# Transformer encoder block with local attention, convolution branch and MLP

A Trainium2 kernel in Tile, and a series of changes to it. Each change is traced through the code, then its result is given.

The kernel normalises the tokens, forms queries, keys and values from weights split into fp16 high and low parts, and runs attention over 64 steps of pair `p`, block `i` and head `e`. One loop over `k` pipelines those steps by fixed lags: logits go to "s" banks, the Vector and Scalar engines form probabilities, `at_turn` transposes them by DMA into `PT`, `at_pv` accumulates a half of four blocks in an "o" bank, and `at_out` copies that bank over the used queries in `QD`. The same loop issues the convolution matmuls through `emit` and resumes weight preparation through `tick`. Gated branches, the output projection and the two MLP layers follow, several of the products being formed by a seven-product scheme. The code enters `tc.manual_schedule()`; the traces follow the order in which it writes its instructions, and semaphores derived from each tile's accesses order the engines and the reuse of slots.

## The inputs

The reference program's inputs, by name, type and shape:

~~~text
x: float32 [1, 1024, 1024]
norm1_g: float32 [1, 1024]
w_in: float32 [1, 1024, 5120]
q_norm_g: float32 [1, 64]
k_norm_g: float32 [1, 64]
rpb: float32 [1, 8, 15, 31]
conv_w: float32 [1, 3, 512]
w_attn_branch: float32 [1, 512, 1024]
w_conv_branch: float32 [1, 512, 1024]
w_o: float32 [1, 1024, 1024]
norm2_g: float32 [1, 1024]
w_mlp_in: float32 [1, 1024, 4096]
w_mlp_out: float32 [1, 4096, 1024]
~~~

## The kernel

This version passes the check below. Parts that the changes do not touch are left out, as marked.

~~~python
from contextlib import ExitStack
from itertools import islice
import numpy as np
import concourse.bass as bass
import concourse.tile as tile
from concourse import mybir
from concourse._compat import with_exitstack
F32 = mybir.dt.float32
F16 = mybir.dt.float16
BF16 = mybir.dt.bfloat16
I32 = mybir.dt.int32
AF = mybir.ActivationFunctionType
OP = mybir.AluOpType
AX = mybir.AxisListType.X
D = 1024
S = 1024
H = 8
HD = 64
FF = 4096
EPS = 1e-6
NEG = -1e30
EXP = 0x7F800000
def plan():
    def block(w, groups, per=2, tiles=8, first=0):
        return [(w, first + k, per, groups) for k in range(0, tiles, per)]
# ... lines 26 to 41 left out
def encoder_block(ctx: ExitStack, tc: tile.TileContext, x, weights, cols, gqk, rel, masks, out):
    nc = tc.nc
    V, A, G, T, SP = nc.vector, nc.scalar, nc.gpsimd, nc.tensor, nc.sync
    base = ctx.enter_context(tc.tile_pool(name="base", bufs=1))
    rawp = ctx.enter_context(tc.tile_pool(name="rawp", bufs=5))
    wsp = ctx.enter_context(tc.tile_pool(name="wsp", bufs=2))
    dram = ctx.enter_context(tc.tile_pool(name="dram", bufs=1, space=bass.MemoryType.DRAM))
    psum = ctx.enter_context(tc.tile_pool(name="psum", bufs=2, space=bass.MemoryType.PSUM))
    ctx.enter_context(tc.manual_schedule())
    banks = {"d": 3, "s": 3, "o": 2}
    def bank(tag):
        return psum.tile([128, 512], F32, name="ps_" + tag, tag=tag, bufs=banks[tag])
    def bank16(tag):
        return psum.tile([128, 1024], F16, name="ps16_" + tag, tag=tag, bufs=banks[tag])
    rc = [0]
    def anybank():
        rc[0] += 1
        return bank("dsodsods"[rc[0] % 8])
    sc = base.tile([128, 512], F32, name="sc")
    sci = sc.bitcast(I32)
    area = {"keep": [0, 0, 144], "prep": [144, 144, 240], "tmp": [240, 240, 512]}
    def cols_of(kind, n):
        a = area[kind]
        if a[1] + n > a[2]:
            assert kind != "keep"
            a[1] = a[0]
        a[1] += n
        return slice(a[1] - n, a[1])
    def keep(n=1):
        return cols_of("keep", n)
    def tmp(n=1):
        return cols_of("tmp", n)
    def at(c, i, n=1):
        return slice(c.start + i, c.start + i + n)
    def mul(a, b, out=None):
        out = out or tmp(a.stop - a.start)
        V.tensor_tensor(sc[:, out], sc[:, a], sc[:, b], op=OP.mult)
        return out
# ... lines 80 to 89 left out
    WAIT = "w"
    def advance(g):
        try:
            return next(g) or True
        except StopIteration:
            return False
    def step(n=1):
        for _ in range(n):
            for g in list(fg):
                if not advance(g):
                    fg.remove(g)
    def tick(n=1):
        for _ in range(n):
            i = 0
            while i < len(bg):
                r = advance(bg[i])
                if not r:
                    bg.pop(i)
                elif r == WAIT and side[0]:
                    i += 1
                else:
                    break
    def drain():
        while fg:
            step()
    def flush():
        forced[0] = True
        while bg:
            tick()
            step()
        forced[0] = False
    late, units, forced, side = [], [0], [False], [False]
    work = [0]
    def apart(mark, n=3, of=units):
        while of[0] < mark + n and not forced[0]:
            yield WAIT
    def built(*chs):
        forced[0] = True
        while not all(ch.split for ch in chs):
            tick()
            step()
        forced[0] = False
    ones, turn = base.tile([128, 132], BF16, name="ones"), [0]
    V.memset(ones, 1.0)
    def ones_col():
        turn[0] = (turn[0] + 1) % 4
        return ones[:, 128 + turn[0]:129 + turn[0]]
    def all_sum(a, out, bk, floor, lag=1):
        T.matmul(bk[:, 0:1], ones[:, 0:128], a, start=True, stop=True)
        yield
        yield from apart(units[0], lag)
        V.tensor_scalar(sc[:, out], bk[:, 0:1], floor, None, op0=OP.max)
        yield
# ... lines 143 to 155 left out
    def settle():
        while late:
            late.pop(0)()
    wpool = {"ws": wsp}
    loads, loaded, done, vhome = [], [0], [0], []
    def load_into(t, ch, p):
        m = ch.widths[p][0] * ch.widths[p][1]
        SP.dma_start(t, bass.AP(tensor=weights.tensor, offset=weights.offset + ch.offs[p], ap=[[m, 128], [1, m]]))
    def load_upto(n):
        while loaded[0] < min(n, len(loads)):
            ch, p = loads[loaded[0]]
            loaded[0] += 1
            t = rawp.tile([128, 1024], F32, name="raw")
            load_into(t[:, :ch.widths[p][0] * ch.widths[p][1]], ch, p)
            ch.raw.append(t)
    class Chunk:
        def __init__(self, kind, widths, tag, rows, half, more):
            self.kind, self.bank = kind, {"V": "o", "Q": "o", "K": "s", "C": "d"}.get(kind)
            self.tag, self.rows, self.widths, self.more = tag, rows, widths, more
            self.offs = []
            self.raw, self.ready, self.half, self.pool = [], more > 0, half, () if half is None else (1,)
            self.split = False
        def prep(self):
# ... lines 179 to 183 left out
            if self.kind in "QKCG":
                self.parts = wsp.tile([128, 2, tot], F16, name="w16_ws", tag="ws")
# ... lines 186 to 194 left out
                yield from apart(units[0], 2 if self.kind == "Q" else 3)
                yield from all_sum(c, b, bank(self.bank) if self.bank else anybank(), 1e-36)
                yield from pow2_half(b, 14, s, self.inv, more=self.more)
            else:
# ... lines 199 to 204 left out
            if self.half is not None:
                if not self.half:
                    vhome.append(wsp.tile([128, 2, 2, tot], F16, name="w16_v", tag="ws"))
                self.parts = vhome[0][:, self.half]
            elif self.kind not in "QKCG":
                self.parts = wpool[self.tag].tile([128, 2, tot], F16, name="w16_" + self.tag, tag=self.tag)
# ... lines 211 to 217 left out
            for it in todo + [None]:
                if prev:
                    p, parts, f = prev
                    for o, m, c in parts:
                        hi, lo = (self.parts[:, w, f + o:f + o + m] for w in range(2))
                        if p in self.pool:
                            G.tensor_tensor(lo, scaled[p][:, o:o + m], hi, op=OP.subtract)
                        else:
# ... lines 226 to 229 left out
                if it:
                    p, parts, f = it
                    if p in self.pool:
                        scaled[p] = w1p.tile([128, 1024], F32, name="scaled", bufs=1)
# ... lines 234 to 242 left out
        def largest(self, rm, a, b):
# ... lines 244 to 258 left out
            if self.kind != "V":
                yield from apart(units[0], 3 if self.kind != "O" else 1 + (self is cO[1]))
            yield from all_sum(c, b, bank(self.bank) if self.bank else anybank(), 1e-30, self.kind != "V")
    def push(*chunks):
        for ch in chunks:
            bg.append(ch.prep())
    rowsA, rowsB, rowsM = keep(4), keep(4), keep(8)
    consts = keep(28)
    g1, g2, gm2 = at(consts, 0, 8), at(consts, 20, 8), keep()
    rows = {"A": lambda j: rowsA, "B": lambda j: rowsB, "O": lambda j: rowsM}
    chunks, offset = {}, 0
    for (kind, j), pieces in plan():
# ... lines 271 to 274 left out
        for p, (k, w) in enumerate(ch.widths):
            ch.offs.append(offset)
            if kind != "X" and (kind, j) != ("1", 0):
                loads.append((ch, p))
            offset += 128 * k * w
# ... lines 280 to 283 left out
    cQ, cK = chunks["Q", 0], chunks["K", 0]
    cG.bank = cA[0].bank = cB[0].bank = "d"
    pqk, pln = ExitStack(), ExitStack()
    wqk = pqk.enter_context(tc.tile_pool(name="pqk", bufs=2, side="right"))
    w1p = pln.enter_context(tc.tile_pool(name="pln", bufs=2, side="right"))
    xt = base.tile([128, 8, D], F32, name="xt", tag="Q")
    u16 = base.tile([128, 4, 2, D], F16, name="u16", tag="K")
    def load_x(b):
        SP.dma_start(xt[:, b], x[b * 128:(b + 1) * 128, :])
    gq = wqk.tile([128, 2, HD], F32, name="gq", bufs=1)
# ... lines 294 to 308 left out
    idi = w1p.tile([128, 128], I32, name="idi", bufs=1)
    ident = w1p.tile([128, 128], F16, name="ident", bufs=1)
    G.iota(idi, pattern=[[1, 128]], base=0, channel_multiplier=-1)
    V.tensor_scalar(ident, idi, 0.0, None, op0=OP.is_equal)
    UT = base.tile([128, 2, 8, S], F16, name="uT", tag="U")
    VT = base.tile([128, 8, 2, 512], F16, name="vT", tag="V")
    def gain(g, top, s, inv):
        m = tmp()
        V.tensor_reduce(sc[:, m], g, axis=AX, op=OP.max, apply_absolute_value=True)
        yield
        V.tensor_scalar(sc[:, m], sc[:, m], 2.0 ** -20, None, op0=OP.max)
        yield
        yield from pow2(m, top, s, inv, floor=False)
# ... lines 322 to 345 left out
    def norm(xin, sq, u, y):
        ss = tmp()
        A.activation(sq, xin, AF.Square, accum_out=sc[:, ss])
        yield
        yield from rstd(ss, D, y, 9)
        A.activation(u[:, 0], xin, AF.Copy, scale=sc[:, y])
        yield
        V.scalar_tensor_tensor(u[:, 1], xin, sc[:, y], u[:, 0], op0=OP.mult, op1=OP.subtract)
# ... lines 354 to 364 left out
    def ln_turn(u16, b, dst):
        SP.dma_start_transpose(dst[:, :, :, b * 128:(b + 1) * 128].rearrange("p s k t -> p (s k) t"),
                               u16.rearrange("p s k -> p (s k)"))
    PASSES = ((0, 0), (0, 1), (1, 0))
    def group(ps, pairs):
        return [(ps, l, r, i == 0, i == len(pairs) - 1) for i, (l, r) in enumerate(pairs)]
    def tok_mms(ps, act, b, ch, nk, w, c, n=512):
        return group(ps, [(act(sa, k)[:, b * 128:(b + 1) * 128], ch.parts[:, sw, k * w + c:k * w + c + n])
                          for k in range(nk) for sa, sw in PASSES])
    def ch_mms(ps, act, half, ch, nk, w, c):
        return group(ps, [(ch.parts[:, sw, k * w + c:k * w + c + 128], act(sa, k)[:, half * 512:half * 512 + 512])
                          for k in range(nk) for sw, sa in PASSES])
    actU = lambda s, k: UT[:, s, k]
    sgq, isgq = keep(), keep()
    sq = w1p.tile([128, D], F32, name="sq", bufs=1)
    ys = keep(8)
    ln = [norm(xt[:, b], sq, u16[:, b % 4], at(ys, b)) for b in range(8)]
    GS = dram.tile([128, 4, 4, 2, 512], F16, name="gs")
    turned, formed = [0], [0]
    SFORM = (6, 8, 10, 12)
    def sforms():
        for n, start in enumerate(SFORM):
# ... lines 387 to 392 left out
            f = wqk.tile([128, 4, 512], F32, name="sform", bufs=1)
            v = wqk.tile([128, 4, 2, 512], F16, name="s16", bufs=2)
# ... lines 395 to 402 left out
    def sform_store(n, v):
        yield from apart(units[0], 1)
        SP.dma_start(GS[:, n], v)
        formed[0] = n + 1
    def ln_step(b, n=1):
        for _ in range(n):
            advance(ln[b])
    def qk_gain():
        g = gq[:, 0]
        V.tensor_tensor(g, g, gq[:, 1], op=OP.mult)
        yield
        yield from gain(g, 11, sgq, isgq)
    def v_unit(b, j, steps, ticks):
        ps = bank("ds"[b % 2])
        n, c = (512, 0) if j is None else (256, 256 * j)
        def post():
            hi, lo = (VT[:, b, s, c:c + n] for s in range(2))
            A.activation(hi, ps[:, :n], AF.Copy, scale=2.0 ** -20)
            V.scalar_tensor_tensor(lo, ps[:, :n], 2.0 ** -20, hi, op0=OP.mult, op1=OP.subtract)
        w = vhome[0] if j is None else vhome[0][:, j]
        unit(group(ps[:, :n], [(UT[:, sa, k, b * 128:(b + 1) * 128], w[..., sw, k * 256:(k + 1) * 256])
                               for k in range(8) for sa, sw in PASSES]), post, steps, ticks)
# ... lines 425 to 454 left out
    for p in range(11):
# ... lines 456 to 462 left out
        for q in (p,) if p < 6 else (2 * p - 6, 2 * p - 5):
            c = q // 2 + 3
            if c < 8 and q % 2 == 0:
                ln_step(c, 2)
                ln_turn(u16[:, c % 4], c, UT)
# ... lines 468 to 472 left out
    def bias_load(p):
        t = wbias.tile([128, 2, 3, 128], F32, name="bias")
        SP.dma_start(t.rearrange("p e b k -> p (e b k)"), rel[p])
        m = wbias.tile([128, 2, 384], F32, name="biasm")
        return t, m
    def bias_make(t, m, e):
        te = t[:, e].rearrange("p b k -> p (b k)")
        V.scalar_tensor_tensor(te, te, sc[:, cinv], mk[:, 0], op0=OP.mult, op1=OP.add)
        G.tensor_tensor(m[:, e], te, mk[:, 1], op=OP.add)
    def qk_vec(ps, inv, kind, res):
        qs = wqk.tile([128, 512], F32, name="qs", bufs=3)
        sq = wqk.tile([128, 512], F32, name="sq", bufs=1)
# ... lines 485 to 500 left out
        t = wqk.tile([128, 8, 2, r, HD], F16, name=kind + "16", tag="q16")
# ... lines 502 to 508 left out
    def finish_qk(n):
        kind, b = todo[n]
        while not q16[n]:
            step()
        dst = QD.rearrange("p a e w t -> p (a e w) t") if kind == "q" else KD
        SP.dma_start_transpose(dst[:, :, b * 128:(b + 1) * 128], q16.pop(n)[0].rearrange("p h w r d -> p (h w r d)"))
    for n, (kind, b) in enumerate(todo):
        ch = cQ if kind == "q" else cK
        if b == 0:
            push(cK if kind == "q" else cConv[0])
        ps = bank("do"[n % 2])
        q16[n] = []
        def post(ps=ps, kind=kind, n=n, ch=ch):
            fg.append(qk_vec(ps, ch.inv, kind, q16[n]))
        unit(tok_mms(ps, actU, b, ch, 8, 512, 0), post, 4, 3)
        if n == 3:
# ... lines 525 to 528 left out
            QD = base.tile([128, 4, 2, 2, S], F16, name="qD", tag="Q")
            KD = base.tile([128, 8, S], F16, name="kD", tag="K")
            pln.close()
            base2 = ctx.enter_context(tc.tile_pool(name="base2", bufs=1))
            BT = base2.tile([128, 2, 4, S], F16, name="bT", tag="B")
            pbias = ExitStack()
            wbias = pbias.enter_context(tc.tile_pool(name="pbias", bufs=2))
            mk = wbias.tile([128, 2, 384], BF16, name="mk", bufs=1)
# ... lines 537 to 549 left out
    def conv_start(j):
        ch = cConv[j]
        ch.cwj = cols_of("prep", 3)
        V.tensor_scalar(sc[:, ch.cwj], sc[:, at(consts, 8 + 3 * j, 3)], sc[:, ch.inv], None, op0=OP.mult)
    conv_start(0)
    push(cConv[1])
    first = [bank("o"), bank("o")]
    for half in range(2):
        unit(ch_mms(first[half], actU, half, cConv[0], 8, 384, 0), None, 8, 4)
# ... lines 559 to 567 left out
    w2p = p2.enter_context(tc.tile_pool(name="p2", bufs=2))
    def perm(t, half=None):
        v = t.rearrange("p (r b c) -> p b r c", r=16, b=8)
        return v if half is None else v[:, 4 * half:4 * half + 4]
    def conv_post(j, g, half, ps, d):
        ch = cConv[j]
        p3 = ps.rearrange("p (b r c) -> p b r c", b=4, r=16)
        if g == 0:
            if half == 0:
                d["z"] = w2p.tile([128, S + 2], F32, name="z", bufs=1)
# ... lines 578 to 581 left out
        if g == 1:
            zn = perm(d["z"][:, 1:S + 1], half)
            V.tensor_tensor(zn, p3, zn, op=OP.mult)
            if half == 1:
                d["cv"] = w2p.tile([128, S], F32, name="cv", bufs=1)
# ... lines 587 to 624 left out
    def conv_mms(first):
        for j in range(4):
# ... lines 627 to 633 left out
                push(cG, cA[0], cB[0])
            d = {}
            for g in range(3):
                for half in range(2):
                    if j == 0 and g == 0:
                        ps = first[half]
                    else:
                        ps = bank("d")
                        yield from ch_mms(ps, actU, half, cConv[j], 8, 384, 128 * g)
                    conv_q.append(conv_post(j, g, half, ps, d))
    conv_q, conv_live, conv_tail = [], [], []
    for k in range(4):
        V.tensor_scalar(sc[:, at(rowsA, k)], sc[:, cV[k // 2].inv], 2.0 ** 20, None, op0=OP.mult)
    for ch in cA:
        ch.ready = True
    def conv_step(n):
        conv_live.extend(conv_q)
        conv_q.clear()
        while conv_live and not advance(conv_live[0]):
            conv_live.pop(0)
        for _ in range(n):
            if conv_tail and not advance(conv_tail[0]):
                conv_tail.pop(0)
    steps = [(p, i, e) for p in range(4) for i in range(8) for e in range(2)]
    N = len(steps)
    st, obank = {}, {}
    def rng(i):
        lo, hi = max(i - 1, 0), min(i + 1, 7)
        return lo, hi - lo + 1
    def at_qk(s):
        p, i, e = steps[s]
        lo, nb = rng(i)
        ps = bank("s")
        for w in range(2):
            T.matmul(ps[:, :nb * 128], QD[:, p, e, w, i * 128:(i + 1) * 128],
                     KD[:, 2 * p + e, lo * 128:(lo + nb) * 128], start=w == 0, stop=w == 1)
        st[s] = {"ps": ps, "n": nb * 128}
    def at_max(s):
        p, i, e = steps[s]
        d = st[s]
        t, m = bias[p]
        if 0 < i < 7:
            bm = m[:, e]
        else:
            bm = (t[:, e, 1:3] if i == 0 else t[:, e, 0:2]).rearrange("p b k -> p (b k)")
        z = d["z"] = w2p.tile([128, 384], F32, name="sz", bufs=5)
        d["mx"] = tmp()
        V.tensor_tensor_reduce(z[:, :d["n"]], d["ps"][:, :d["n"]], bm, sc[:, cneg], 3.0e38, OP.add, OP.min,
                               accum_out=sc[:, d["mx"]])
    def at_exp(s):
        d = st[s]
        if s % 2 == 0:
            d["sums"] = tmp(2)
        d["sm"] = at(st[s - s % 2]["sums"], s % 2)
        z = d["z"][:, :d["n"]]
        A.activation(z, z, AF.Exp, scale=-1.0, bias=sc[:, d["mx"]], accum_out=sc[:, d["sm"]])
    def at_recip(s):
        r = tmp(2)
        V.reciprocal(sc[:, r], sc[:, st[s]["sums"]])
        V.tensor_scalar(sc[:, r], sc[:, r], 2.0 ** 14, None, op0=OP.mult)
        st[s]["r"], st[s + 1]["r"] = at(r, 0), at(r, 1)
    def at_hi(s):
        d = st[s]
        n, e = d["n"], s % 2
        P = d["P"] = w2p.tile([128, 1536], F16, name="P16", bufs=3) if e == 0 else st[s - 1]["P"]
        d["hi"], d["lo"] = (P[:, (2 * e + w) * n:(2 * e + w + 1) * n] for w in range(2))
        A.activation(d["hi"], d["z"][:, :n], AF.Copy, scale=sc[:, d["r"]])
    def at_lo(s):
        d = st[s]
        V.scalar_tensor_tensor(d["lo"], d["z"][:, :d["n"]], sc[:, d["r"]], d["hi"], op0=OP.mult, op1=OP.subtract)
    def at_turn(s):
        d = st[s]
        PT = d["PT"] = w2p.tile([128, 12, 128], F16, name="PT", bufs=3)
        SP.dma_start_transpose(PT[:, :4 * d["n"] // 128], d["P"][:, :4 * d["n"]])
    def at_pv(s):
        p, i, _ = steps[s]
        lo, nb = rng(i)
        if i % 4 == 0:
            obank[p] = bank("o")
        O = obank[p]
        seq = [(k, sp, sv) for k in range(nb) for sp, sv in PASSES]
        for n, (k, sp, sv) in enumerate(seq):
            for e in range(2):
                hd = (2 * p + e) * HD
                T.matmul(O[64 * e:64 * e + 64, (i % 4) * 128:(i % 4 + 1) * 128],
                         VT[:, lo + k, sv, hd:hd + HD], st[s]["PT"][:, (2 * e + sp) * nb + k],
                         start=n == 0, stop=n == len(seq) - 1)
        for e in range(2):
            del st[s + e]
    def at_out(s):
        p, i, _ = steps[s]
        if i % 4 == 3:
            O = obank[p]
            half = slice((i // 4) * 512, (i // 4 + 1) * 512)
            hi, lo_ = QD[:, p, 0, 0, half], QD[:, p, 0, 1, half]
            A.activation(hi, O, AF.Copy, scale=2.0 ** -14)
            V.scalar_tensor_tensor(lo_, O, 2.0 ** -14, hi, op0=OP.mult, op1=OP.subtract)
    conv = conv_mms(first)
    def emit(n):
        for ps, l, r, a, b in islice(conv, n):
            T.matmul(ps, l, r, start=a, stop=b)
    for k in range(N + 11):
        p, w = k // 16, k % 16
        if p < 3 and w == 3:
            bias[p + 1] = bias_load(p + 1)
        if p < 3 and w in (9, 11):
            bias_make(*bias[p + 1], (w - 9) // 2)
        ok = lambda d: 0 <= k - d < N
        if ok(0):
            at_qk(k)
        emit(4)
        if ok(1):
            at_max(k - 1)
        if ok(4):
            at_hi(k - 4)
        if k % 2 and ok(3):
            at_recip(k - 3)
        if ok(5):
            at_lo(k - 5)
        if k % 2 == 0 and ok(6):
            at_turn(k - 6)
        if ok(1):
            at_exp(k - 1)
        units[0] += 1
        conv_step(1)
        tick(1)
        emit(4 if k % 4 == 0 else 3)
        if k % 2 == 1 and ok(9):
            at_pv(k - 9)
        if k % 2 == 0 and ok(10):
            at_out(k - 10)
    emit(1000)
    while conv_live or conv_tail or conv_q:
        conv_step(1)
    for ch in cB:
        ch.ready = True
    built(cG)
    p2.close()
    pbias.close()
    p3 = ExitStack()
    wpool["wa"] = wpool["wb"] = p3.enter_context(tc.tile_pool(name="wab", bufs=2))
    w3p = p3.enter_context(tc.tile_pool(name="p3", bufs=2))
    M = (base.tile([128, 8, S], F16, name="mH", tag="K"), base.tile([128, 8, S], F16, name="mL", tag="V"))
    actA = lambda s, k: QD[:, k, 0, s]
    actB = lambda s, k: BT[:, s, k]
    s4T = w3p.tile([128, 2, 4, 512], F16, name="s4T", bufs=1)
    free = lambda o: (lambda s: QD[:, o + s, 1].rearrange("p w t -> p (w t)").rearrange("p (k t) -> p k t", k=4))
    FORM = [lambda s: UT[:, s, 0:4, 0:512], lambda s: UT[:, s, 4:8, 0:512], lambda s: UT[:, s, 0:4, 512:1024],
            lambda s: UT[:, s, 4:8, 512:1024], free(0), free(2), lambda s: s4T[:, s]]
    actS = lambda f, s, k: FORM[f](s)[:, k]
    def turn_s(i, f):
        for n in range(4):
            for s in range(2):
                SP.dma_start_transpose(FORM[f](s)[:, :, 128 * n:128 * n + 128], GS[:, n, i, s])
    for i, f in ((1, 4), (2, 5), (3, 6)):
        turn_s(i, f)
    def sum_of(sm):
        b, a = cols_of("prep", 1), ones_col()
        V.tensor_reduce(sc[:, b], sc[:, sm], axis=AX, op=OP.add)
        V.tensor_copy(a, sc[:, b])
        return a, work[0]
    def scale_of(am, more, n=3):
        a, mark = am
        yield from apart(mark, n * 6144, work)
        b, s, inv = cols_of("prep", 1), cols_of("prep", 1), keep()
        yield from all_sum(a, b, anybank(), 1e-36)
        yield from pow2_half(b, 14, s, inv, more)
        return s, inv
    def rows_scaled(ch, g):
        for i in range(2):
            while len(ch.raw) <= i:
                yield WAIT
            for k in range(4):
                v = ch.raw[i].rearrange("p (n k c) -> p k n c", n=2, k=4)[:, k]
                A.activation(v, v, AF.Copy, scale=sc[:, at(g, 4 * i + k)])
            yield
    def forms_sum(ch, t, gap):
        sm = cols_of("prep", 2)
        for i in range(2):
            while len(ch.raw) <= i:
                yield WAIT
            A.activation(t[:, 2:4].rearrange("p a c -> p (a c)"), ch.raw[i], AF.Square, accum_out=sc[:, at(sm, i)])
            yield
        ch.r = [ch.raw[i].rearrange("p (n m) -> p n m", n=2) for i in range(2)]
        (w11, w12), (w21, w22) = ([r[:, 0], r[:, 1]] for r in ch.r)
        for o, a, b in ((0, w11, w12), (1, w12, w22), (2, t[:, 0], w22), (3, t[:, 2], w21)):
            G.tensor_tensor(t[:, o], a, b, op=OP.add)
        yield from apart(work[0], gap * 6144, work)
        ch.sum = sum_of(sm)
        yield
    def parts(todo, s, then):
        prev = None
        for n, it in enumerate(todo + [None]):
            if prev:
                o, w = prev
                V.scalar_tensor_tensor(o(1), w, sc[:, s], o(0), op0=OP.mult, op1=OP.subtract)
                then(n - 1)
            if it:
                o, w = it
                A.activation(o(0), w, AF.Copy, scale=sc[:, s])
            prev = it
            yield
    def forms_split(ch, t, s, P):
        def then(n):
            if n == 1 and ch is not c1[0]:
                done[0] += 2
                load_upto(done[0] + 5)
        r = ch.r
        todo = [(0, 1, r[0][:, 0:1]), (1, 3, r[1]), (3, 5, t[:, 0:2]), (5, 7, t[:, 2:4])]
        yield from parts([((lambda i, a=a, b=b: P[:, a:b, i]), w) for a, b, w in todo], s, then)
    def prep_s(n):
        ch = cS[n]
        t = w3p.tile([128, 4, 512], F32, name="gsum", bufs=1)
        yield from rows_scaled(ch, g1)
        yield from forms_sum(ch, t, 2)
        s, ch.inv = yield from scale_of(ch.sum, 9, 2)
        while done[0] < ch.first:
            yield WAIT
        ch.P = wsp.tile([128, 7, 2, 512], F16, name="w16_s", tag="ws")
        yield from forms_split(ch, t, s, ch.P)
        ch.split = True
    SEVEN = {1: (0, 0), 6: (4, 5), 5: (2, 3), 4: (3, 6), 2: (1, 1), 7: (5, 4), 3: (6, 2)}
    def seven(P, act, c0, c1, posts, steps, ticks, order=(1, 6, 5, 4, 2, 7, 3)):
        ps = {}
        at_w = P if callable(P) else lambda w, i, k: P[:, w, i, k * 128:k * 128 + 128]
        for i in order:
            f, w = SEVEN[i]
            ps[i] = anybank()[:, c0:c1]
            post = posts.get(i)
            unit(group(ps[i], [(at_w(w, sw, k), act(f, sa, k)[:, c0:c1])
                               for k in range(4) for sw, sa in PASSES]),
                 post and (lambda post=post: post(ps)), steps, ticks)
    def m_split(n, m, s):
        A.activation(M[0][:, n], m, AF.Copy, scale=sc[:, s])
        yield
        V.scalar_tensor_tensor(M[1][:, n], m, sc[:, s], M[0][:, n], op0=OP.mult, op1=OP.subtract)
    def m_done(n, m):
        mx, s = tmp(), tmp()
        V.tensor_reduce(sc[:, mx], m, axis=AX, op=OP.max, apply_absolute_value=True)
        yield
        yield from pow2(mx, 14, s, at(rowsM, n))
        yield from m_split(n, m, s)
    def gate_units(n, tail=None):
        sg = w3p.tile([128, 4, 512], F32, name="sg")
# ... lines 878 to 886 left out
        def post7(ps):
            V.tensor_tensor(z[2], ps[7], z[1], op=OP.add)
            V.tensor_tensor(z[1], ps[5], z[1], op=OP.subtract)
            V.tensor_tensor(z[3], ps[5], z[2], op=OP.subtract)
            V.tensor_tensor(z[2], ps[4], z[2], op=OP.add)
            if tail:
                A.activation(sg[:, 2:], sg[:, 2:], AF.Sigmoid, scale=sc[:, cS[n].inv])
                tail(sg, 1)
        def post3(ps):
            V.tensor_tensor(z[1], ps[3], z[1], op=OP.add)
            c = 2 if tail else 4
            A.activation(sg[:, :c], sg[:, :c], AF.Sigmoid, scale=sc[:, cS[n].inv])
            if tail:
                tail(sg, 0)
# ... lines 901 to 906 left out
    def branch_units(n, post):
        j, cc = n // 2, (n % 2) * 128
        for g, act, ch in ((0, actA, cA[j]), (1, actB, cB[j])):
            built(ch)
            for half in range(2):
                ps = anybank()
                unit(ch_mms(ps, act, half, ch, 4, 256, cc),
                     lambda ps=ps, g=g, half=half, ch=ch: post(g, half, ps, sc[:, ch.inv]), 2, 4)
    for n in range(8):
# ... lines 916 to 918 left out
        m = w3p.tile([128, 2, 512], F32, name="m", bufs=1)
# ... lines 920 to 926 left out
            def post(g, half, ps, iv, sg=sg, m=m):
                t = sg[:, 2 * half + g]
                V.scalar_tensor_tensor(t, ps, iv, t, op0=OP.mult, op1=OP.mult)
                if g == 1:
                    V.tensor_tensor(m[:, half], sg[:, 2 * half], t, op=OP.add)
            branch_units(n, post)
            late.append(lambda n=n, mf=mf: fg.append(m_done(n, mf)))
        else:
            push(cO[0])
            tick(4)
            y = w3p.tile([128, 4, 512], F32, name="gsum", bufs=1)
# ... lines 938 to 952 left out
            def last(sg, half):
                o = slice(2 * half, 2 * half + 2)
                V.tensor_tensor(sg[:, o], sg[:, o], y[:, o], op=OP.mult)
                V.tensor_tensor(m[:, half], sg[:, 2 * half], sg[:, 2 * half + 1], op=OP.add)
                t = slice(512 * half, 512 * half + 512)
                A.activation(M[0][:, 7, t], m[:, half], AF.Copy, scale=sc[:, s7])
                V.scalar_tensor_tensor(M[1][:, 7, t], m[:, half], sc[:, s7], M[0][:, 7, t],
                                       op0=OP.mult, op1=OP.subtract)
            gate_units(7, last)
            u2T = base.tile([128, 4, 2, 4, 512], F16, name="u2T", tag="U")
# ... lines 963 to 965 left out
            X1 = base.tile([128, 8, D], F32, name="x1", tag="Q")
# ... lines 967 to 974 left out
    w4p = p4.enter_context(tc.tile_pool(name="p4", bufs=2))
    U2 = (u2T,
          w4p.tile([128, 3, 2, 4, 512], F16, name="u2x", bufs=1))
    HS = [dram.tile([128, 7, 4, 512], F32, name=f"hs{s}") for s in range(4)]
    actM = lambda s, k: M[s][:, k]
    actU2 = lambda f, s, k: U2[f // 4][:, f % 4, s, k]
    def sums(f, sub):
        z = [f[:, i] for i in range(7)]
        for o, a, b, op in ((5, 0, 2, OP.subtract), (2, 2, 3, OP.subtract), (4, 2, 0, OP.subtract), (6, 1, 4, OP.add)):
            sub.tensor_tensor(z[o], z[a], z[b], op=op)
            yield
    pair_done, fv, halves, last_done = [0], [], {}, []
    def squares(n, ss, blocks=(0, 1), c=slice(0, D)):
        a = (c.stop - c.start) // 128
        for i in blocks:
            A.activation(SQJ[:, :a], X1[:, n + 4 * i, c].rearrange("p (a t) -> p a t", a=a), AF.Square,
                         accum_out=sc[:, at(ss, i)])
        yield
    def last_block(i):
        ss, y = tmp(2), tmp(1)
        yield from squares(3, ss, (i,), slice(512, D))
        ss = at(ss, i)
        V.tensor_tensor(sc[:, ss], sc[:, ss], sc[:, at(halves[3], i)], op=OP.add)
        yield from rstd(ss, D, y, 9)
        if i == 0:
            fv.append((base.tile([128, 7, 512], F32, name="form", tag="V"),
                       wsp.tile([128, 7, 2, 512], F16, name="v16", tag="ws")))
        A.activation(fv[-1][0][:, 2 * i:2 * i + 2].rearrange("p a t -> p (a t)"), X1[:, 3 + 4 * i], AF.Copy,
                     scale=sc[:, y])
        last_done.append(i)
        yield
    def pair(n):
        if n == 3:
            while 0 not in last_done:
                yield
            yield from last_block(1)
            f, v = fv[-1]
        else:
            ss, y = tmp(2), tmp(2)
            yield from squares(n, ss)
            yield from rstd(ss, D, y, 9)
            while pair_done[0] < n:
                yield
            if not n:
                fv.append((w4p.tile([128, 7, 512], F32, name="form", tag="as"),
                           w4p.tile([128, 7, 2, 512], F16, name="v16", tag="as")))
            f, v = fv[-1]
            for i in range(2):
                A.activation(f[:, 2 * i:2 * i + 2].rearrange("p a t -> p (a t)"), X1[:, n + 4 * i], AF.Copy,
                             scale=sc[:, at(y, i)])
                yield
        yield from sums(f, V)
        for a, b in ((0, 4), (4, 7)):
            A.activation(v[:, a:b, 0], f[:, a:b], AF.Copy)
        yield
        for a, b in ((0, 4), (4, 7)):
            V.tensor_tensor(v[:, a:b, 1], f[:, a:b], v[:, a:b, 0], op=OP.subtract)
            yield
            while 0 not in ready:
                yield
            SP.dma_start_transpose(U2[a // 4][:, :, :, :, 128 * n:128 * n + 128]
                                   .rearrange("p f s k t -> p (f s k) t"), v[:, a:b].rearrange("p f s k -> p (f s k)"))
        pair_done[0] = n + 1
    pe_done, ready = [-2], set()
    TAGS = ((base2, "B"), (base, "K"), (base, "V"))
    tsum = {}
    def gate(i):
        while pe_done[0] < i - 2 or (i == 2 and pair_done[0] < 4):
            yield
    def need(i):
        while i not in ready:
            assert bg
            forced[0] = True
            tick()
            step()
        forced[0] = False
    P1 = {}
    def sums1(q):
        ch = c1[q]
        if q == 0:
            tsum[0] = U2[1][:, 2].rearrange("p s k t -> p (s k t)").bitcast(F32).rearrange("p (i c) -> p i c", i=4)
        elif q % 2 == 0:
            while q == 2 and pair_done[0] < 4:
                yield
            t = wsp.tile([128, 2, 4, 512], F32, name="tsum", tag="ws")
            for i in range(2):
                tsum[q + i] = t[:, i]
        yield from rows_scaled(ch, g2)
        yield from forms_sum(ch, tsum[q], 3 if q else 0)
    def prep1(q):
        ch = c1[q]
        s, ch.inv = yield from scale_of(ch.sum, 9, 1)
        yield from gate(q)
        pool, tag = TAGS[q % 3]
        P = P1[q] = pool.tile([128, 7, 2, 512], F16, name="w16_1", tag=tag)
        yield from forms_split(ch, tsum[q], s, P)
        ready.add(q)
        if 1 < q < 15:
            yield from sums1(q + 1)
    SQJ = U2[1][:, 0, :, :, 384:512].rearrange("p s k t -> p (s k) t").bitcast(BF16)
    m_free = [False]
    def prep_m():
        ch = c1[1]
        yield from rows_scaled(ch, g2)
        sm = cols_of("prep", 2)
        for i in range(2):
            A.activation(SQJ, ch.raw[i].rearrange("p (a t) -> p a t", a=8), AF.Square, accum_out=sc[:, at(sm, i)])
            yield
        ch.sum = sum_of(sm)
        yield
        s, ch.inv = yield from scale_of(ch.sum, 9, 3)
        (w11, w12), (w21, w22) = ([ch.raw[i].rearrange("p (n m) -> p n m", n=2)[:, j] for j in range(2)]
                                  for i in range(2))
        while not m_free[0]:
            yield WAIT
        last = w4p.tile([128, 2, 512], F16, name="t4", bufs=1)
        def place(f, n=1):
            if f == 6:
                return lambda i: last[:, i].rearrange("p (k c) -> p k c", k=4)
            k, c = 4 * (f // 3), 128 * (f % 3)
            return lambda i: M[0][:, k:k + 4, 512 * i + c:512 * i + c + 128]
        def form(w):
            return w.rearrange("p (k c) -> p k c", k=4)
        def then(n):
            if n < 4:
                o, a, b = ((w11, w11, w12), (w12, w12, w22), (w22, w22, w11), (w21, w21, w22))[n]
                V.tensor_tensor(o, a, b, op=OP.add)
        yield from parts([(place(f), form(w)) for f, w in ((0, w11), (2, w22), (1, w21))], s,
                         lambda n: then(n if n < 1 else 1) if n < 2 else (then(2), then(3)))
        yield from parts([(place(f), form(w)) for f, w in ((3, w11), (4, w12), (5, w22), (6, w21))], s, lambda n: None)
        done[0] += 2
        load_upto(done[0] + 5)
        P1[1] = lambda w, i, k: place(w)(i)[:, k]
        ready.add(1)
        yield from sums1(2)
    push(cO[1])
    def proj(b, half, post=None, mms=None):
        ps = anybank()
        def fin():
            o = X1[:, b, 512 * half:512 * half + 512]
            V.scalar_tensor_tensor(o, ps, sc[:, cO[half].inv], o, op0=OP.mult, op1=OP.add)
            if post:
                post()
        mm = tok_mms(ps, actM, b, cO[half], 8, 512, 0)
        if mms is None:
            unit(mm, fin, 6, 8 if half else 4)
        else:
            mms.append((mm, fin))
    def wait(n):
        for _ in range(n):
            yield
    def first1():
        yield from sums1(0)
        yield from prep1(0)
    bg.extend([first1(), prep_m()])
    side[0] = True
    two = []
    for b in (4, 5):
        proj(b, 0, None, two)
    unit(two[0][0][:21])
    unit(two[1][0][:21])
    for mm, fin in two:
        unit(mm[21:], fin, 6, 4)
    for b in (0, 1, 2, 6):
        proj(b, 0)
    built(cO[1])
    for n in range(3):
# ... lines 1142 to 1172 left out
    def quad(q, c0=0, c1=512):
        need(q)
        if c0 == 0:
# ... lines 1176 to 1178 left out
            AS[q] = w4p.tile([128, 7, 512], F32, name="as", tag="as")
        ps = {}
        z = [AS[q][:, i, c0:c1] for i in range(7)]
        def post6(ps):
            V.tensor_tensor(z[5], ps[6], z[4], op=OP.add)
            if c0:
                post5(ps)
        def post5(ps):
            V.tensor_tensor(z[1], ps[5], z[5], op=OP.subtract)
        def post7(ps):
            V.tensor_tensor(z[6], ps[7], z[5], op=OP.add)
            V.tensor_tensor(z[2], ps[4], z[6], op=OP.add)
            V.tensor_tensor(z[3], ps[5], z[6], op=OP.subtract)
        def post3(ps):
            V.tensor_tensor(z[1], ps[3], z[1], op=OP.add)
            if c1 == 512:
                fg.append(h_done(q))
        seven(P1[q], actU2, c0, c1, {
            1: lambda ps: A.activation(z[4], ps[1], AF.Copy),
            6: post6, 5: None if c0 else post5,
            2: lambda ps: V.tensor_tensor(z[0], ps[2], z[4], op=OP.add),
            7: post7, 3: post3}, 2 if c1 == 512 else 3, 5, (1, 2, 5, 4, 6, 7, 3) if c0 else (1, 6, 5, 4, 2, 7, 3))
    def whole(q):
        quad(q)
        pe_done[0] = q + 1
# ... lines 1204 to 1217 left out
    def w2x_load(s):
        pool = later["pool"] if s == 1 else wsp
        X2[s] = pool.tile([128, 4, 1024], F32, name="w2x", tag="w2x" if s == 1 else "ws", bufs=1 if s == 1 else 2)
        for i in range(4):
            load_into(X2[s][:, i], c2x[s], i)
    def h_load(n):
        s, f = n // 7, ORDER[n % 7][0]
        later["h", n] = later["hf"][:, n % 4]
        SP.dma_start(later["h", n], HS[s][:, f])
    ORDER = ((0, "w11"), (4, "t2"), (1, "w21"), (5, "t3"), (2, "t1"), (3, "t4"), (6, "w22"))
    def prep2(s):
# ... lines 1229 to 1235 left out
        if s == 0:
            yield from gate(16)
            OPS[16] = TAGS[16 % 3][0].tile([128, 2, 2, 2048], F16, name="ops", tag=TAGS[16 % 3][1])
# ... lines 1239 to 1254 left out
        if s == 0:
            yield from gate(17)
            P = OPS[17] = TAGS[17 % 3][0].tile([128, 2, 2, 2048], F16, name="ops", tag=TAGS[17 % 3][1])
# ... lines 1258 to 1264 left out
        for o, (f, name) in enumerate(ORDER):
            n = 7 * s + o
            i = 16 + n
            yield from gate(i)
            pool, tag = TAGS[i % 3]
            if n > 1:
                OPS[i] = pool.tile([128, 2, 2, 2048], F16, name="ops", tag=tag)
            P = OPS[i]
# ... lines 1273 to 1308 left out
    def first2():
        h0 = wsp.tile([128, 2, 4, 512], F32, name="h0", tag="ws")
        w2x_load(0)
        later["h", 0] = h0[:, 0]
        SP.dma_start(h0[:, 0], HS[0][:, 0])
        later["t2"] = lambda: h0[:, 1].rearrange("p (a k) t -> p a (k t)", a=2)
        yield from wait(12)
# ... lines 1316 to 1319 left out
    later["hf"] = base.tile([128, 4, 4, 512], F32, name="hf", tag="U")
# ... lines 1321 to 1327 left out
    w5p = later["pool"] = p5.enter_context(tc.tile_pool(name="p5", bufs=1, reuse_waits="tile"))
    acc = {i: w5p.tile([128, 4, 512], F32, name=f"acc{i}") for i in (1, 6, 7)}
    t2 = w5p.tile([128, 2, 1024], F32, name="t2")
    later["t2"] = lambda: t2
    later["junk"] = w5p.tile([128, 2048], BF16, name="junk")
    combined = set()
    PLACE = {2: ((0, 0),), 4: ((4, 512), (0, 512)), 5: ((4, 0),), 6: ((0, 512),)}
    SUM = {0: 1, 1: 6, 3: 7}
# ... lines 1336 to 1351 left out
    for n in range(28):
        s, o = n // 7, n % 7
        need(16 + n)
        P = OPS.pop(16 + n)
        inv = c2[s].inv
        for j in range(4):
            bk = anybank()
            for c, m in ((0, 256), (256, 256)) if n == 27 and j == 3 else ((0, 512),):
                ps = bk[:, c:c + m]
                def post(ps=ps, j=j, o=o, s=s, c=c, m=m, inv=inv):
# ... lines 1362 to 1370 left out
                    before = {2: 0, 4: 3, 5: 3, 6: 1}[o]
                    while s == 3 and (j, before) not in combined:
                        step()
                    for b, d in PLACE[o]:
# ... lines 1375 to 1399 left out
def kernel(x, norm1_g, w_in, q_norm_g, k_norm_g, rpb, conv_w, w_attn_branch, w_conv_branch, w_o,
# ... lines 1401 to 1403 left out
    a = {k: np.asarray(v) for k, v in dict(
        x=x, g1=norm1_g, w_in=w_in, gq=q_norm_g, gk=k_norm_g, w_a=w_attn_branch,
        w_b=w_conv_branch, w_o=w_o, g2=norm2_g, w_1=w_mlp_in, w_2=w_mlp_out).items()}
    x0 = a["x"][0]
    arrays = {"x": x0.reshape(16, 8, 8, D).transpose(1, 0, 2, 3).reshape(S, D)}
# ... lines 1409 to 1412 left out
    arrays["cols"] = np.concatenate([a["g1"].reshape(8, 128).T, np.asarray(conv_w)[0]
                                     .reshape(3, 4, 128).transpose(2, 1, 0).reshape(128, 12),
                                     a["g2"].reshape(8, 128).T], 1)
    arrays["gqk"] = np.concatenate([a["gq"][0], a["gk"][0]])
    pad = np.zeros((H, 31, 31), np.float32)
# ... lines 1418 to 1428 left out
    args = {k[3:]: nc.dram_tensor(k, v.shape, mybir.dt.from_np(v.dtype), kind="ExternalInput").ap()
            for k, v in arrays.items()}
    args["out"] = nc.dram_tensor("out_y", (S, D), F32, kind="ExternalOutput").ap()
# ... lines 1432 to 1437 left out
~~~

## The check

Each version is built for the chip and then run in the instruction-level simulator with its race detector on. The run must end, and the outputs must be finite and agree with the reference within bounds. A version can fail by a data race (a PSUM bank conflict among them), a semaphore race, a deadlock, NaN or inf, wrong values, a read of memory that it has not written, or a refusal by the build. The simulator fills memory that was never written with NaN and refuses most reads of bytes that still belong to an earlier tile. Tile gives a tile its slot at its first write; tiles of one tag take their slots in the order in which the code first writes them, while other ready work may be reordered; a deadlock over slots is found when the kernel is built.

## Change 1, to the kernel above

This one passes the check and is taken as given; a later change starts from it.

~~~diff
--- before.py
+++ after.py
@@ -709,8 +709,8 @@
         p, i, _ = steps[s]
         lo, nb = rng(i)
         if i % 4 == 0:
-            obank[p] = bank("o")
-        O = obank[p]
+            obank[p, i // 4] = bank("o")
+        O = obank[p, i // 4]
         seq = [(k, sp, sv) for k in range(nb) for sp, sv in PASSES]
         for n, (k, sp, sv) in enumerate(seq):
             for e in range(2):
@@ -723,7 +723,7 @@
     def at_out(s):
         p, i, _ = steps[s]
         if i % 4 == 3:
-            O = obank[p]
+            O = obank[p, i // 4]
             half = slice((i // 4) * 512, (i // 4 + 1) * 512)
             hi, lo_ = QD[:, p, 0, 0, half], QD[:, p, 0, 1, half]
             A.activation(hi, O, AF.Copy, scale=2.0 ** -14)
@@ -732,7 +732,7 @@
     def emit(n):
         for ps, l, r, a, b in islice(conv, n):
             T.matmul(ps, l, r, start=a, stop=b)
-    for k in range(N + 11):
+    for k in range(N + 15):
         p, w = k // 16, k % 16
         if p < 3 and w == 3:
             bias[p + 1] = bias_load(p + 1)
~~~

## Change 2, on top of change 1

This one passes the check and is taken as given; some later changes start from it.

~~~diff
--- before.py
+++ after.py
@@ -703,7 +703,7 @@
         V.scalar_tensor_tensor(d["lo"], d["z"][:, :d["n"]], sc[:, d["r"]], d["hi"], op0=OP.mult, op1=OP.subtract)
     def at_turn(s):
         d = st[s]
-        PT = d["PT"] = w2p.tile([128, 12, 128], F16, name="PT", bufs=3)
+        PT = d["PT"] = w2p.tile([128, 12, 128], F16, name="PT", bufs=4)
         SP.dma_start_transpose(PT[:, :4 * d["n"] // 128], d["P"][:, :4 * d["n"]])
     def at_pv(s):
         p, i, _ = steps[s]
@@ -757,11 +757,11 @@
         units[0] += 1
         conv_step(1)
         tick(1)
-        emit(4 if k % 4 == 0 else 3)
-        if k % 2 == 1 and ok(9):
-            at_pv(k - 9)
-        if k % 2 == 0 and ok(10):
-            at_out(k - 10)
+        emit(4 if k % 8 == 0 else 3)
+        if k % 2 == 1 and ok(11):
+            at_pv(k - 11)
+        if k % 2 == 0 and ok(14):
+            at_out(k - 14)
     emit(1000)
     while conv_live or conv_tail or conv_q:
         conv_step(1)
~~~

## Change 3, on top of change 2

~~~diff
--- before.py
+++ after.py
@@ -709,8 +709,8 @@
         p, i, _ = steps[s]
         lo, nb = rng(i)
         if i % 4 == 0:
-            obank[p, i // 4] = bank("o")
-        O = obank[p, i // 4]
+            obank[p] = bank("o")
+        O = obank[p]
         seq = [(k, sp, sv) for k in range(nb) for sp, sv in PASSES]
         for n, (k, sp, sv) in enumerate(seq):
             for e in range(2):
@@ -723,7 +723,7 @@
     def at_out(s):
         p, i, _ = steps[s]
         if i % 4 == 3:
-            O = obank[p, i // 4]
+            O = obank[p]
             half = slice((i // 4) * 512, (i // 4 + 1) * 512)
             hi, lo_ = QD[:, p, 0, 0, half], QD[:, p, 0, 1, half]
             A.activation(hi, O, AF.Copy, scale=2.0 ** -14)
@@ -732,7 +732,7 @@
     def emit(n):
         for ps, l, r, a, b in islice(conv, n):
             T.matmul(ps, l, r, start=a, stop=b)
-    for k in range(N + 15):
+    for k in range(N + 13):
         p, w = k // 16, k % 16
         if p < 3 and w == 3:
             bias[p + 1] = bias_load(p + 1)
@@ -760,8 +760,8 @@
         emit(4 if k % 8 == 0 else 3)
         if k % 2 == 1 and ok(11):
             at_pv(k - 11)
-        if k % 2 == 0 and ok(14):
-            at_out(k - 14)
+        if k % 2 == 0 and ok(12):
+            at_out(k - 12)
     emit(1000)
     while conv_live or conv_tail or conv_q:
         conv_step(1)
~~~

The change keys `obank` by `p` alone, calls `at_out` at a lag of 12 instead of 14, and shortens the attention loop to `N + 13` iterations. Two things are to be checked: whether `obank[p]` names the bank of the finished half whenever `at_out` reads it, and whether the loop reaches the last `at_pv` and the last `at_out`.

`at_pv(s)` runs at k = s + 11 and `at_out(s)` now at k = s + 12. With g = 2p + i // 4, the bank of a half is bound at k = 8g + 11, and its four blocks are issued at k = 8g + 11, 13, 15 and 17. `at_out(8g + 6)` follows at k = 8g + 18. The next binding, by the block with `i % 4 == 0` of half g + 1, comes at k = 8g + 19. For a first half that binding has the same key `p`, and it lies one trip after the read; for a second half it has key p + 1. So `obank[p]` names a bank with all 512 columns written. Its slot passes to half g + 2 at k = 8g + 27, after the read.

The loop covers k = 0 to 76. The last pair starts at s = 62: its `at_pv` falls at k = 73, which is odd, and its `at_out` at k = 74, which is even. All eight halves are therefore copied into `QD` before `actA` is used. In trips 75 and 76 every `ok(d)` in use with a matching parity is false, since 75 - 11 and 76 - 12 are already 64.

Verdict: it passes the check.

Result: the version passed the check.

## Change 4, to the kernel above

~~~diff
--- before.py
+++ after.py
@@ -732,7 +732,7 @@
     def emit(n):
         for ps, l, r, a, b in islice(conv, n):
             T.matmul(ps, l, r, start=a, stop=b)
-    for k in range(N + 11):
+    for k in range(N + 13):
         p, w = k // 16, k % 16
         if p < 3 and w == 3:
             bias[p + 1] = bias_load(p + 1)
@@ -757,11 +757,11 @@
         units[0] += 1
         conv_step(1)
         tick(1)
-        emit(4 if k % 4 == 0 else 3)
-        if k % 2 == 1 and ok(9):
-            at_pv(k - 9)
-        if k % 2 == 0 and ok(10):
-            at_out(k - 10)
+        emit(4 if k % 8 == 0 else 3)
+        if k % 2 == 1 and ok(11):
+            at_pv(k - 11)
+        if k % 2 == 0 and ok(12):
+            at_out(k - 12)
     emit(1000)
     while conv_live or conv_tail or conv_q:
         conv_step(1)
~~~

The change calls `at_pv` at a lag of 11 and `at_out` at 12, runs `N + 13` iterations, and emits the fourth convolution matmul every eighth iteration. Two things are to be checked: whether three `PT` buffers suffice for every `at_turn` to follow the `at_pv` that frees its slot, and whether `at_out` reads `obank[p]` before `at_pv` rebinds it for the next half.

For the pair of steps numbered t, `at_turn` writes `PT` at k = 2t + 6 and `at_pv` reads it at k = 2t + 11. The tag has three buffers, so pair t + 3 takes the same slot, and its `at_turn` is at k = 2t + 12. The matmuls that free the slot are issued one trip before the transpose that waits for it, and they need nothing from that transpose. Pairs t + 1 and t + 2, written at 2t + 8 and 2t + 10, hold the other two slots. Three buffers suffice without a circle.

With g = 2p + i // 4, `at_pv` binds a half's bank at k = 8g + 11 and writes its last block at k = 8g + 17. `at_out(8g + 6)` reads `obank[p]` at k = 8g + 18, and the next half binds at k = 8g + 19. The read meets the complete bank, and half g + 2 reuses the slot only at k = 8g + 27. The final `at_pv` and `at_out` fall at k = 73 and 74, inside `range(N + 13)`. `emit` still draws from the one generator `conv`, and `emit(1000)` issues what is left of it.

Verdict: it passes the check.

Result: the version passed the check.

## Change 5, on top of change 2

~~~diff
--- before.py
+++ after.py
@@ -709,8 +709,8 @@
         p, i, _ = steps[s]
         lo, nb = rng(i)
         if i % 4 == 0:
-            obank[p, i // 4] = bank("o")
-        O = obank[p, i // 4]
+            obank[p] = bank("o")
+        O = obank[p]
         seq = [(k, sp, sv) for k in range(nb) for sp, sv in PASSES]
         for n, (k, sp, sv) in enumerate(seq):
             for e in range(2):
@@ -723,7 +723,7 @@
     def at_out(s):
         p, i, _ = steps[s]
         if i % 4 == 3:
-            O = obank[p, i // 4]
+            O = obank[p]
             half = slice((i // 4) * 512, (i // 4 + 1) * 512)
             hi, lo_ = QD[:, p, 0, 0, half], QD[:, p, 0, 1, half]
             A.activation(hi, O, AF.Copy, scale=2.0 ** -14)
~~~

The change keys `obank` by `p` alone in `at_pv` and `at_out`, with their lags left at 11 and 14. Two things are to be checked: whether the two "o" slots are each evacuated before `at_pv` first writes a further tile of that tag, and whether `obank[p]` names the bank of the finished half at the moment `at_out` reads it.

Tag "o" has two slots. With g = 2p + i // 4, a half's tile is first written at k = 8g + 11, its last matmul is issued at k = 8g + 17, and `at_out` is called at k = 8g + 20. Half g + 2 first writes the same slot at k = 8g + 27. Every access to a tile is thus issued before its slot is taken again, and no slot passes on too early.

The name is another matter. For p = 0, `at_pv(8)` has i = 4 and runs at k = 19, where `obank[p] = bank("o")` replaces the first half's bank. It writes only columns 0 to 127. At k = 20 `at_out(6)`, with i = 3, takes `O = obank[p]` and reads all 512 columns in `A.activation(hi, O, AF.Copy, scale=2.0 ** -14)`.

Blocks 5, 6 and 7 are issued only at k = 21, 23 and 25, so columns 128 to 511 still belong to the earlier "o" tile of that slot, and the read is refused. A chip would be harmed too: it would store foreign sums in the first half of `QD`, and the first half's own bank would never be copied out.

Verdict: it reads memory that it has not written, or goes out of bounds.

Result: the version read memory that it had not written, or went out of bounds.

~~~text
RuntimeError: Attempt to read data for psum tensor ps_o_2038 (id: 69) accessed memory that's potentially conflicting with
  - ps_o_1463 (line 53, id: 40)
~~~

## Change 6, on top of change 2

~~~diff
--- before.py
+++ after.py
@@ -732,7 +732,7 @@
     def emit(n):
         for ps, l, r, a, b in islice(conv, n):
             T.matmul(ps, l, r, start=a, stop=b)
-    for k in range(N + 15):
+    for k in range(N + 11):
         p, w = k // 16, k % 16
         if p < 3 and w == 3:
             bias[p + 1] = bias_load(p + 1)
~~~

The change shortens the attention loop from `N + 15` to `N + 11` iterations, with `at_pv` at a lag of 11 and `at_out` at a lag of 14. Two things are to be checked: whether every convolution matmul is issued by `emit` before `conv_live` and `conv_tail` are drained, and whether the loop reaches the `at_out` call of every half, so that `QD` holds the attention output that `actA` reads.

Each trip asks `emit` for 4 and then 3 matmuls, or 4 when `k % 8 == 0`. Over 75 trips that is 75 · 7 + 10 = 535. The printed `yield from ch_mms(...)` gives 8 · 3 = 24 matmuls for each of 22 combinations of `j`, `g` and `half`, which is 528. Moreover `emit(1000)` stands after the loop and before `while conv_live or conv_tail or conv_q`. The convolution matmuls are all issued ahead of the drain.

`at_out(s)` runs at k = s + 14 and acts where `i % 4 == 3`, at s = 6, 14, ..., 62. That makes k = 20, 28, ..., 68, 76. `range(N + 11)` ends at k = 74, so the call for s = 62, with p = 3 and i = 7, is never made. Its `at_pv` did run at k = 73, and the filled bank is left unread.

`QD[:, 3, 0, 0, 512:1024]` and `QD[:, 3, 0, 1, 512:1024]` therefore keep the transposed queries from `finish_qk`. `actA` reads them at k = 3 in `branch_units`, for `half` 1. The bytes are written and finite, but they are queries in place of attention output, so the values are wrong.

Verdict: it gives wrong values.

Result: the version gave wrong values.

~~~text
output 0 (1, 1024, 1024): relative error 1.963e+01 (under 2e-2 is asked for); farthest at (0, 941, 527): -25181.8359375 for 350.30224609375
~~~

## Change 7, to the kernel above

~~~diff
--- before.py
+++ after.py
@@ -1059,14 +1059,15 @@
             t = wsp.tile([128, 2, 4, 512], F32, name="tsum", tag="ws")
             for i in range(2):
                 tsum[q + i] = t[:, i]
-        yield from rows_scaled(ch, g2)
+        if q != 2:
+            yield from rows_scaled(ch, g2)
         yield from forms_sum(ch, tsum[q], 3 if q else 0)
     def prep1(q):
         ch = c1[q]
         s, ch.inv = yield from scale_of(ch.sum, 9, 1)
         yield from gate(q)
         pool, tag = TAGS[q % 3]
-        P = P1[q] = pool.tile([128, 7, 2, 512], F16, name="w16_1", tag=tag)
+        P = P1[q] = pool.tile([128, 7 if q else 8, 2, 512], F16, name="w16_1", tag=tag)
         yield from forms_split(ch, tsum[q], s, P)
         ready.add(q)
         if 1 < q < 15:
~~~

The change skips `rows_scaled(ch, g2)` in `sums1` for `q == 2` and allocates the `w16_1` tile of `prep1` with eight forms instead of seven for `q == 0`. Two things are to be checked: whether the larger `w16_1` tile fits the slot of tag "B" and has no unwritten form read, and whether `c1[2].raw` carries the factor `g2` when `forms_sum` reads it.

The tile for `q == 0` has 8 · 2 · 512 fp16 elements, 16384 bytes per partition, in tag "B" of `base2`. `BT`, of the same tag, has 2 · 4 · 1024 fp16 elements, also 16384 bytes, and a slot is sized for the largest tile of its tag. `forms_split` writes forms 0:1, 1:3, 3:5 and 5:7. The weight indices in `SEVEN` run from 0 to 6, so `seven` never reads the unwritten form 7. The larger tile does no harm.

`sums1(2)` is entered from `prep_m` with `ch = c1[2]`. The new test skips `rows_scaled`, so both raw tiles still hold the plain weights when `forms_sum` takes their squares and sums. Chunk 0 gets its gains in `sums1(0)` and chunk 1 gets them in `prep_m`, each through `rows_scaled(ch, g2)`.

The activations do not supply the factor: `pair` and `last_block` scale `X1` only by the `rstd` column `y` before the forms are transposed into `U2`. `scale_of` uses one sum for the whole chunk and restores nothing per row. So `quad(2)` multiplies by weights without `g2`, and that block of hidden columns, with the outputs fed by it, is wrong wherever a gain is not 1.

Verdict: it gives wrong values.

Result: the version gave wrong values.

~~~text
output 0 (1, 1024, 1024): relative error 2.480e-01 (under 2e-2 is asked for); farthest at (0, 803, 645): -94.83695983886719 for -356.313232421875
~~~
